# A change to a kernel

A Trainium2 kernel in raw Bass. Each change is traced through the code before it is run; then its result is given, and at the end why.

## The inputs

From the reference program:

~~~python
D_MODEL = 1024
BATCH = 1
SEQ = 256
DEPTH = 1
N_BRANCH = 4
BRANCH_WIDTH = 512
RWKV_HEADS = 8
RWKV_HEAD_DIM = BRANCH_WIDTH // RWKV_HEADS
RWKV_DECAY_RANK = 64
RWKV_ICL_RANK = 64
RWKV_VALUE_RANK = 32
RWKV_GATE_RANK = 128
RWKV_LNX_EPS = 64e-5
HGRN_HEADS = 4
HGRN_HEAD_DIM = BRANCH_WIDTH // HGRN_HEADS
MLSTM_HEADS = 4
MLSTM_HEAD_DIM = BRANCH_WIDTH // MLSTM_HEADS
CHUNK = 64
LRU_BLOCKS = 8
LRU_BLOCK_DIM = BRANCH_WIDTH // LRU_BLOCKS
LRU_C = 8.0
CONV_WIDTH = 4
N_EXPERTS = 32
TOP_K = 4
D_EXPERT = 1024
SWIGLU_LIMIT = 7.0
SWIGLU_ALPHA = 1.702
EXPERT_BLOCK = 128
D_PLE = 256
LN_EPS = 1e-5
NORM_EPS = 1e-6
DEEPNORM_ALPHA = (2 * DEPTH) ** 0.25
DEEPNORM_BETA = (8 * DEPTH) ** -0.25
RWKV_SPLITS = (BRANCH_WIDTH, BRANCH_WIDTH, BRANCH_WIDTH, RWKV_DECAY_RANK, RWKV_ICL_RANK, RWKV_GATE_RANK)
RWKV_COLS = 3 * BRANCH_WIDTH + RWKV_DECAY_RANK + RWKV_ICL_RANK + RWKV_GATE_RANK
HGRN_COLS = 4 * BRANCH_WIDTH
MLSTM_COLS = 4 * BRANCH_WIDTH + 2 * MLSTM_HEADS
def setup_inputs(seed=0):
    out = dict(first_inputs(seed))
    for name, value in second_inputs(seed + 1).items():
        if name != "x":
            out[name + "_2"] = value
    return out
def setup_inputs(seed=0):
    import zlib
    import numpy as np
    out = dict(_drawn_inputs(seed))
    spreads = {}
    factors = {'rwkv_w2': 4.174,
     'rwkv_a0': 3.367,
     'rwkv_k_k': 3.4,
     'rwkv_k_a': 3.491,
     'rwkv_lnx_g': 4.004,
     'rwkv_lnx_b': 6.003,
     'hgrn_norm_w': 3.9,
     'mlstm_conv_b': 5.312,
     'mlstm_i_bias': 200.0,
     'mlstm_norm_w': 3.444,
     'lru_bx': 22.247,
     'lru_ba': 37.956,
     'router_b': 2.779,
     'expert_b_gu': 8.0,
     'expert_b_down': 6.397,
     'ln2_b': 2.947,
     'norm_g_2': 3.534,
     'b_ada_2': 8.0,
     'pool_scale_2': 2.982}
    for name, (base, spread) in spreads.items():
        noise = np.random.default_rng([zlib.crc32(name.encode()), seed]).standard_normal(out[name].shape)
        drawn = base * np.exp(spread * noise) if base else spread * noise
        out[name] = jnp.asarray(drawn.astype(out[name].dtype))
    for name, factor in factors.items():
        out[name] = (out[name] * factor).astype(out[name].dtype)
    return out
~~~

## The kernel

This version passes the check below. Parts that the changes do not touch are left out, as marked.

~~~python
import numpy as np
import concourse.bass as bass
from concourse import mybir
from contextlib import ExitStack
F32 = mybir.dt.float32
I32 = mybir.dt.int32
ALU = mybir.AluOpType
ACT = mybir.ActivationFunctionType
AX = mybir.AxisListType
P = 128
T = 256
TT = T // P
D = 1024
KD = D // P
W = 512
KW = W // P
CH = 64
# ... lines 18 to 22 left out
CAP = 64
# ... lines 24 to 26 left out
GROUPS = 3
# ... lines 28 to 36 stand in the diff
NCONST = _place()
BKT = 384
def constants():
    c = np.zeros((P, NCONST), np.float32)
    s, t = np.arange(P)[:, None], np.arange(P)[None, :]
    def put(name, v):
        at, n = CONST[name]
        c[:, at:at + n] = np.broadcast_to(v, (P, n))
    put("ident", s == t)
# ... lines 46 to 62 stand in the diff
    nf = np.maximum(m, 1).astype(np.float32)
    large = 16 + (np.log(nf / np.float32(16)) / np.float32(np.log(2048 / 16)) * np.float32(16)).astype(np.int32)
    bucket = np.where(m < 16, m, np.minimum(large, 31))
    hot = (bucket[None, :] == np.arange(32)[:, None]) * 8.0 * (n >= 0)
    mask = np.zeros((24, BKT), np.float32)
# ... lines 68 to 70 left out
        mask[h] = np.where(ok, 0.0, NEG)
# ... lines 72 to 74 left out
    at = 0
# ... lines 76 to 102 left out
SMALL = ([f"x {i}" for i in range(4)] + ["vectors", "vectors2"]
         + ["D gx 0", "D gx 1", "D ga 0", "D ga 1"]
         + [f"ada {i}" for i in range(4)] + ["C row 0", "C row 1", "C col"] + [f"C S {h}" for h in range(4)]
# ... lines 106 to 122 stand in the diff
         + [f"{n} {h}" + s_ for h in range(HEADS) for n, s_ in (("T", " 0"), ("T", " 1"), ("T", " 2"), ("O", ""))]
# ... lines 124 to 128 left out
HIGH = RING + 3 * UNIT
# ... lines 130 to 135 left out
def small_no(name):
    return SMALL.index(name)
def build(nc, ins, consts, outs):
    stack = ExitStack()
    with stack:
        arena = stack.enter_context(nc.sbuf_tensor("arena", [P, ARENA], F32))
        proj_bank = [stack.enter_context(nc.psum_tensor(f"proj{i}", [P, 512], F32)) for i in range(4)]
# ... lines 143 to 145 left out
        def sig(name):
            if name not in signals:
                signals[name] = stack.enter_context(nc.semaphore(name.replace(" ", "_")))
            return signals[name]
        def room(at, *shape):
            n = int(np.prod(shape))
            v = arena[:, at:at + n]
            if len(shape) == 2:
                v = v.rearrange("p (a b) -> p a b", b=shape[1])
            if len(shape) == 3:
                v = v.rearrange("p (a b c) -> p a b c", b=shape[1], c=shape[2])
            return v
        def over(v, n):
            return v.unsqueeze(len(v.shape)).to_broadcast(list(v.shape) + [n])
        def along(v, n):
            return v.unsqueeze(1).to_broadcast([v.shape[0], n, v.shape[1]])
        at = 0
        CO = room(at, NCONST); at += NCONST
# ... lines 164 to 180 left out
        LOW = at
        assert LOW + 11790 <= RING, (LOW, RING)
        def c(name, lo=0, hi=None):
            a, n = CONST[name]
            return CO[:, a + lo:a + (n if hi is None else hi)]
        def pv(name, lo=0, hi=None):
            a, n = VEC[name]
            return PV[:, a + lo:a + (n if hi is None else hi)]
        ident = c("ident")
        at = HIGH
# ... lines 191 to 201 left out
        at = LOW
# ... lines 203 to 217 left out
        at = HIGH
# ... lines 219 to 234 left out
        at = LOW
# ... lines 236 to 242 stand in the diff
        S_all = room(LOW + 8 * (T + 1), 4, 256)
        at = HIGH
        norm = room(at + 4096, KW, T)
# ... lines 246 to 255 stand in the diff
        Ysq = room(sl[3], TT * 8, CH)
        tmpA = room(sl[2], KW, T)
# ... lines 258 to 260 left out
        at = LOW
# ... lines 262 to 300 left out
        at = LOW - 1024
# ... lines 302 to 305 left out
        at = SMALLS
# ... lines 307 to 319 left out
        at = LOW
# ... lines 321 to 326 left out
        at = HIGH
        HK = room(at, 24, T); at += 24 * T
# ... lines 329 to 334 left out
        pooled = room(HIGH + 2176, KW, T)
# ... lines 336 to 342 left out
        MERGED2 = MERGED
# ... lines 344 to 350 stand in the diff
        def unit_source(name):
# ... lines 352 to 416 left out
        def _(sp):
            def first_expert(u):
                sp.dma_start(expert_room(u), expert_unit(0, u)[0]).then_inc(sig(f"expert_in_{u}"), 16)
            sp.dma_start(XTOK, ins["x"][0].rearrange("(j p) d -> p j d", p=P)).then_inc(sig("x_loaded"), 16)
            for n, name in enumerate(UNITS):
                if n >= 3:
                    sp.wait_ge(*unit_used(UNITS[n - 3]))
                src, _ = unit_source(name)
                if n == 0:
                    sp.dma_start(weights(name)[:, :, 0:T], src[:, :, 0:T]).then_inc(sig("first_half"), 16)
                    sp.dma_start(weights(name)[:, :, T:W], src[:, :, T:W]).then_inc(sig("unit_in_0"), 16)
                    continue
                sp.dma_start(weights(name), src).then_inc(sig(f"unit_in_{n % 3}"), 16)
                if n == 2:
                    sp.dma_start(CO[:, P:], consts["consts"][:, P:]).then_inc(sig("const_loaded"), 16)
                if name == "Wb A":
# ... lines 433 to 439 stand in the diff
            sp.wait_ge(*unit_used("out 0"))
            first_expert(3)
            sp.wait_ge(*unit_used("out 1"))
            first_expert(4)
            sp.dma_start(PLEW[:, 0:4, :], ple_rows[:, 0:4, :]).then_inc(sig("ple_in"), 16)
            sp.wait_ge(sig("x1_done"), 2)
            sp.dma_start(PLEW[:, 4:8, :], ple_rows[:, 4:8, :]).then_inc(sig("ple_in"), 16)
            sp.wait_ge(*unit_used("pp"))
            first_expert(5)
            sp.wait_ge(sig("total_ready"), 1)
            n_steps = sp.value_load(total[0:1, 0:1], min_val=EXPERTS, max_val=EXPERTS * T // CAP)
            with sp.Fori(1, n_steps) as i:
                for u in range(6):
                    if u < 4:
                        sp.wait_ge(sig("gu_used"), 4 * i + (u - 3))
# ... lines 455 to 476 left out
            for j in range(TT):
                for half in range(2):
                    cols = slice(half * W, half * W + W)
# ... lines 480 to 483 left out
        def _(pool):
            pool.dma_start(ifb[0:4, 0:1], ins["mlstm_i_bias"].rearrange("a b -> b a")).then_inc(sig("ifb_loaded"), 16)
            pool.dma_start(ifb[0:4, 1:2], ins["mlstm_f_bias"].rearrange("a b -> b a")).then_inc(sig("ifb_loaded"), 16)
            for n, (lo, src) in enumerate(((0, ins["c_2"][0]), (8, ins["norm_g_2"][0]), (16, ins["b_ada_2"][0]))):
                cnt = 24 if n == 2 else 8
                pool.dma_start(PROW2[lo:lo + cnt, :], src.rearrange("(a b) -> a b", b=P)).then_inc(sig("prow2_loaded"), 16)
# ... lines 490 to 492 left out
            for t_, name in ((WX, "lru_wx"), (WAD, "lru_wa")):
                for odd in range(2):
                    pool.dma_start(t_[64 * odd:64 * odd + 64, :, 64 * odd:64 * odd + 64],
                                   ins[name][0, odd::2].rearrange("g i j -> i g j")).then_inc(sig("wx_loaded"), 16)
# ... lines 497 to 499 left out
            pool.wait_ge(sig("proj_full"), proj_no("A g 1") + 1)
# ... lines 501 to 509 stand in the diff
            pool.wait_ge(sig("merged"), 4)
            for dst, src in ((RW, ins["router_w"][0].rearrange("(k p) e -> p k e", p=P)),
# ... lines 512 to 515 left out
                pool.dma_start(dst, src).then_inc(sig("router_loaded"), 16)
# ... lines 517 to 522 stand in the diff
        @block.tensor
        def _(pe):
# ... lines 525 to 533 left out
            def small(name):
                n = small_no(name)
                if n >= 4:
                    pe.wait_ge(sig("small_out"), n - 3)
                return small_bank[n % 4]
# ... lines 539 to 686 left out
            for l in range(8):
# ... lines 688 to 700 left out
                if l < 7:
# ... lines 702 to 716 stand in the diff
                w = unit(what)
                b, m = divmod(quarter, 2)
# ... lines 719 to 751 left out
            for i in range(2):
                ps = small(f"A kk {i}")
                pe.matmul(ps[:, :], c("headsum"), bA[:, 2 * i:2 * i + 2, :], start=True, stop=True).then_inc(sig("small_full"), 1)
# ... lines 755 to 763 left out
            for i in range(2):
                ps = small(f"A bonus {i}")
# ... lines 766 to 779 stand in the diff
                w = unit(f"Wb {b}")
                ps = small(f"Wb {b} {i}")
                for m in range(2):
# ... lines 783 to 789 stand in the diff
                to_tokens(name, src)
            turned("B yT", tB2.rearrange("p a b -> p (a b)").rearrange("p (j n) -> p j n", j=TT), "B_normed")
# ... lines 792 to 794 left out
            to_tokens("Kt", kA)
# ... lines 796 to 804 stand in the diff
                    merge_quarter("C", 0)
                elif l == 2:
                    merge_quarter("C", 3)
                elif l == 3:
# ... lines 809 to 815 stand in the diff
                    product(f"D{l}", DTa, X, i)
# ... lines 817 to 820 left out
                elif l == 3:
# ... lines 822 to 828 stand in the diff
                    merge_quarter("C", 2)
                    pe.wait_ge(sig("table_loaded"), 48)
                    pe.matmul(small("bias")[0:24, 0:BKT], RELB, HOT, start=True, stop=True).then_inc(sig("small_full"), 1)
# ... lines 832 to 834 left out
                    gate_quarter("G B 1", 0)
# ... lines 836 to 847 stand in the diff
            merge_quarter("B", 2)
# ... lines 849 to 873 stand in the diff
                pe.wait_ge(sig("A_u"), ch + 1)
                ps = small(f"A S {ch}")
                for h in range(8):
                    ho = 64 * (h % 2)
# ... lines 878 to 881 left out
            def u_rows(ch):
                po = 64 * (ch % 2)
                pe.wait_ge(sig("A_state"), ch)
                for h in (0, 2, 4, 6, 1, 3, 5, 7):
                    ho = 64 * (h % 2)
                    if h < 2:
                        ps = small(f"A U {ch} {h}")
                    mm = pe.matmul(ps[po:po + 64, (h // 2) * CH:(h // 2 + 1) * CH], GT[ho:ho + 64, h // 2, ch * CH:ch * CH + CH],
# ... lines 890 to 912 stand in the diff
                ps = small(f"A yT {j}")
# ... lines 914 to 916 left out
            gate_quarter("G A 0", 0)
# ... lines 918 to 935 stand in the diff
            y_turned(1)
# ... lines 937 to 973 left out
            def embedding(i):
# ... lines 975 to 980 left out
                ps, lo = proj_bank[proj_no(f"pp {n}") % 4], quarter * T
# ... lines 982 to 1031 left out
            def scatter(tiles_=range(TT)):
                for j in tiles_:
                    for half in range(2):
                        lo = CAP * half
# ... lines 1036 to 1175 left out
            def scores(h):
                ho = 64 * (h % 2)
# ... lines 1178 to 1186 left out
            for h in range(HEADS):
# ... lines 1188 to 1200 left out
                pe.wait_ge(sig("small_out"), small_no(f"T {h} 2") + 1)
# ... lines 1202 to 1208 left out
            for i in range(2):
                ps = small(f"aT {i}")
                for m in range(2):
# ... lines 1212 to 1218 stand in the diff
                for m in range(2):
                    mm = pe.matmul(ps[:, m * T:m * T + T], POOLW[:, 2 * i + m, :], pooled[:, 2 * i + m, :], start=True, stop=True)
                mm.then_inc(sig("small_full"), 1)
            pe.wait_ge(sig("small_out"), small_no("aT 1") + 1)
# ... lines 1223 to 1236 left out
        def _(act):
            count = {}
            def do(ins_, s="act_chain"):
                count[s] = count.get(s, 0) + 1
                ins_.then_inc(sig(s), 1)
                act.wait_ge(sig(s), count[s])
# ... lines 1243 to 1344 left out
            def low_rank(nm, dst, bias):
                for i in range(2):
                    n = proj_no(f"A {nm} {i}")
                    act.wait_ge(sig("proj_full"), n + 1)
                    for m in range(2):
                        op = act.activation(dst[:, 2 * i + m, :], proj_bank[n % 4][:, m * T:m * T + T], ACT.Sigmoid,
                                            bias=pv(bias, 2 * i + m, 2 * i + m + 1))
# ... lines 1352 to 1496 left out
        def _(dve):
            count = {}
            def do(ins_, s="dve_chain"):
                count[s] = count.get(s, 0) + 1
                ins_.then_inc(sig(s), 1)
                dve.wait_ge(sig(s), count[s])
            def full(name):
                n = small_no(name)
                dve.wait_ge(sig("small_full"), n + 1)
                assert count.get("small_out", 0) == n, (name, n, count.get("small_out", 0))
                return small_bank[n % 4]
            def tiles(ps, n=T):
                return ps[:, :].rearrange("p (a b) -> p a b", b=n)
# ... lines 1510 to 1516 left out
                        do(TTn(m, tiles(ps), g, ALU.mult), "small_out")
                    else:
                        do(TTn(g, tiles(ps), g, ALU.mult), "small_out")
# ... lines 1520 to 1523 left out
                do(dve.tensor_copy(XT[:, 2 * g:2 * g + 2, :], tiles(full(f"x {g}"))), "small_out")
# ... lines 1525 to 1555 left out
            for nm, dst in (("gx", gx), ("ga", ga)):
                bias = "lru_bx" if nm == "gx" else "lru_ba"
                for i in range(2):
                    do(TTn(dst[:, 2 * i:2 * i + 2, :], tiles(full(f"D {nm} {i}")), over(pv(bias, 2 * i, 2 * i + 2), T), ALU.add), "small_out")
# ... lines 1560 to 1647 left out
                do(dve.tensor_copy(hC[:, 4 * j:4 * j + 4, :], tiles(full(f"C num {j}"), P)), "small_out")
            do(dve.tensor_copy(denC, full("C den")[:, 0:8]), "small_out")
# ... lines 1650 to 1667 left out
            def level(l):
# ... lines 1669 to 1683 left out
            def shifted(n):
                dve.wait_ge(sig("proj_out"), proj_no("A r 0") + n + 1)
                ms = slice(2 * n, 2 * n + 2)
# ... lines 1687 to 1690 left out
                do(TTn(aB[:, 4 * j:4 * j + 4, :], tiles(full(f"B diag {j}"), P), along(ident, 4), ALU.mult), "small_out")
# ... lines 1692 to 1694 left out
                    do(TTn(t_, tiles(full(f"B level {l} {j}"), P), along(c("level", l * P, l * P + P), 4), ALU.mult), "small_out")
# ... lines 1696 to 1705 left out
            do(dve.tensor_copy(aX, tiles(full("B cross"), P)), "small_out")
# ... lines 1707 to 1712 left out
                do(dve.tensor_copy(o2B[:, 4 * j:4 * j + 4, :], tiles(full(f"B o {j}"), P)), "small_out")
# ... lines 1714 to 1717 left out
                do(TS(norm[:, 2 * i:2 * i + 2, :], tiles(full(f"A kk {i}")), 1e-24, None, ALU.max), "small_out")
# ... lines 1719 to 1731 left out
            dve.wait_ge(sig("A_exps"), 2)
# ... lines 1733 to 1756 stand in the diff
                for m in range(2):
                    ct = 2 * i + m
                    do(STT(YT["B"][:, ct, :], ps[:, m * T:m * T + T], pv("hgrn_norm_w", ct, ct + 1), gB[:, ct, :], ALU.mult, ALU.mult),
                       "small_out" if m == 1 else "dve_chain")
# ... lines 1761 to 1780 stand in the diff
                    do(TTn(TAB, full("bias")[0:24, 0:BKT], TAB, ALU.add), "small_out")
# ... lines 1782 to 1785 left out
            do(TTn(gA, gA, over(pv("rwkv_lnx_g"), T), ALU.mult))
# ... lines 1787 to 1803 stand in the diff
            def u_rows(ch):
# ... lines 1805 to 1809 left out
                dve.nop().then_inc(sig("A_u"), 1)
            def state(ch):
# ... lines 1812 to 1816 left out
                else:
# ... lines 1818 to 1827 stand in the diff
                do(TS(stA[:, 1, hs], stA[:, 1, hs], 1.0 / CH, 64e-5, ALU.mult, ALU.add), "A_var")
# ... lines 1829 to 1832 left out
            def y_gated(j):
                ps = full(f"A yT {j}")
                dve.wait_ge(sig("table_stored"), 16)
                cols = slice(j * P, j * P + P)
                do(TTn(YT["A"][:, :, cols], tiles(ps, P), gA[:, :, cols], ALU.mult), "small_out")
# ... lines 1838 to 1853 stand in the diff
            y_gated(1)
# ... lines 1855 to 1865 left out
            def residual(j, half_):
                cols = slice(half_ * W, half_ * W + W)
# ... lines 1868 to 1871 left out
                    do(dve.tensor_copy(XT[:, 4 * g:4 * g + 4, j * P:j * P + P], tiles(full(f"x1 {j} {g}"), P)), "small_out")
# ... lines 1873 to 2008 left out
                do(dve.tensor_copy(gateB[:, i * W:i * W + W], full(f"gateB {i}")[:, :]), "small_out")
            do(dve.memset(u0[:, :, 0:16], 0.0))
            def maxima(h):
                for b, (gs, lo, n) in enumerate(((slice(0, 2), 0, T), (slice(2, 3), 2 * T, T), (slice(0, 3), 3 * T, P))):
                    k = proj_no(f"L {h} {b}")
                    dve.wait_ge(sig("proj_full"), k + 1)
                    bias = HK.rearrange("p (g h) c -> p g h c", g=GROUPS)[:, gs, h, T - n:T]
# ... lines 2016 to 2028 left out
                    do(dve.tensor_copy(PTr[:, 512 * b:512 * b + n], full(f"T {h} {b}")[:, 0:n]), "small_out")
# ... lines 2030 to 2034 left out
            dve.wait_ge(sig("zsig"), 1)
# ... lines 2036 to 2047 stand in the diff
            for i in range(2):
                do(dve.tensor_copy(attnT[:, 2 * i:2 * i + 2, :], tiles(full(f"aT {i}"))), "small_out")
# ... lines 2050 to 2063 left out
                    do(TTn(g if n else m, tiles(ps), g, ALU.mult), "small_out")
# ... lines 2065 to 2068 left out
            def last(j):
# ... lines 2070 to 2076 left out
                for half in range(2):
                    cols = slice(half * W, half * W + W)
# ... lines 2079 to 2081 left out
def kernel(**inputs):
# ... lines 2083 to 2087 left out
    arrays, ins, consts = {}, {}, {}
    for name, a in inputs.items():
        a = _np.ascontiguousarray(a)
        if not a.size or name in UNUSED:
            continue
# ... lines 2093 to 2099 stand in the diff
    build(nc, ins, consts, [out])
    r = _run(nc, [arrays], core_ids=[0])
    return r.results[0]["out"]
~~~

## The check

Each version is built for the chip and then run in the instruction-level simulator with its race detector on. The run must end, and the outputs must be finite and agree with the reference within bounds. A version can fail by a data race, a semaphore race, a deadlock, NaN or inf, wrong values, a read of memory that it has not written, or a refusal by the build. The simulator fills memory that was never written with NaN and refuses most reads of bytes that still belong to an earlier tile.

## Change 1, to the kernel above

~~~diff
--- before.py
+++ after.py
@@ -28,9 +28,9 @@
 CONST = {}
 def _place():
     at = 0
-    for name, n in (("ident", 128), ("headsum", 128), ("level", 7 * 128), ("strict64", 128), ("upper64", 128),
+    for name, n in (("ident", 128), ("headsum", 128), ("level", 7 * 128), ("strict64", 64), ("upper64", 64), ("eye64", 64),
                     ("upper", 128), ("strict", 128), ("ones", 256), ("eye32", 32), ("slot", 64), ("reset64", 256),
-                    ("poolcnt", 1024), ("headrow", 1024)):
+                    ("level64", 1024), ("headrow", 1024)):
         CONST[name] = (at, n)
         at += n
     return at
@@ -46,17 +46,23 @@
     put("headsum", s // CH == t // CH)
     put("level", np.concatenate([(s // (2 * h) == t // (2 * h)) & (s % (2 * h) < h) & (t % (2 * h) >= h)
                                  for h in (1, 2, 4, 8, 16, 32, 64)], 1))
-    put("strict64", (s // CH == t // CH) & (s < t))
-    put("upper64", (s // CH == t // CH) & (s <= t))
+    s64, t64 = s % CH, t[:, 0:CH]
+    put("strict64", s64 < t64)
+    put("upper64", s64 <= t64)
+    put("eye64", s64 == t64)
     put("upper", s <= t)
     put("strict", s < t)
     put("ones", 1.0)
     put("eye32", s % EXPERTS == np.arange(EXPERTS)[None, :])
     put("slot", np.arange(64)[None, :])
     put("reset64", (np.arange(256) % CH != 0)[None, :])
-    put("poolcnt", np.concatenate([1.0 / np.minimum(np.arange(T) + 1, w) for w in (2, 4, 8, 16)])[None, :])
+    at = CONST["level64"][0]
+    c[:, at:at + 6 * CH] = np.concatenate([(s64 // (2 * h) == t64 // (2 * h)) & (s64 % (2 * h) < h) & (t64 % (2 * h) >= h)
+                                           for h in (1, 2, 4, 8, 16, 32)], 1)
     put("headrow", np.arange(1024)[None, :] // P == s)
     return c
+def pool_counts():
+    return np.concatenate([1.0 / np.minimum(np.arange(T) + 1, w) for w in (2, 4, 8, 16)]).astype(np.float32)
 def bias_tables():
     n = 255 - np.arange(BKT)
     m = np.clip(n, 0, 255)
@@ -106,17 +112,17 @@
          + ["C num 0", "C num 1", "C den", "C yT 0", "C yT 1"]
          + [f"Wb D {i}" for i in range(4)]
          + ["B diag 0", "B diag 1"] + [f"B level {l} {j}" for l in range(7) for j in range(2)] + ["B cross"]
-         + ["B o 0", "B o 1", "A kk 0", "A kk 1"] + [f"A NT {i}" for i in range(4)]
-         + ["A bonus 0", "A bonus 1"] + [f"A X0 {i}" for i in range(4)] + ["B yT 0", "B yT 1"]
+         + ["B o 0", "B o 1", "A kk 0", "A kk 1"] + [f"A NT {i}" for i in range(2)]
+         + ["A bonus 0", "A bonus 1"] + [f"A X0 {i}" for i in range(2)] + ["B yT 0", "B yT 1"]
          + [x for l in range(1, 5) for x in
-            [f"A X{l} {i}" for i in range(4)] + ([f"Wb C {(0, 3)[l - 1]}"] if l < 3 else [])
-            + [f"A D{l} {i}" for i in range(4)] + (["Wb C 1"] if l == 1 else [])
-            + [f"A DT{l} {i}" for i in range(4)] + (["Wb C 2", "bias"] if l == 1 else [])]
-         + [f"A X5 {i}" for i in range(4)] + ["Wb B 0"] + [f"A AkT {i}" for i in range(4)] + ["Wb B 1"]
-         + [f"A DT5 {i}" for i in range(4)] + ["Wb B 2"] + [f"A RbT {i}" for i in range(4)]
-         + ["A W 0", "A W 1", "Wb B 3", "A RkT 0", "A RkT 1", "A GT 0", "A GT 1", "A RkT 2", "A RkT 3", "A U0 0", "A U0 1"]
-         + ["A S 0", "A U 1 0", "A U 1 1", "A S 1", "A Y 0", "A Y 1", "A U 2 0", "A U 2 1", "A S 2", "A U 3 0", "A U 3 1"]
-         + ["A Y 2", "A Y 3", "A yT 0", "A yT 1"]
+            [f"A X{l} {i}" for i in range(2)] + ([f"Wb C {(0, 3)[l - 1]}"] if l < 3 else [])
+            + [f"A D{l} {i}" for i in range(2)] + (["Wb C 1"] if l == 1 else [])
+            + [f"A DT{l} {i}" for i in range(2)] + (["Wb C 2", "bias"] if l == 1 else [])]
+         + [f"A X5 {i}" for i in range(2)] + ["Wb B 0"] + [f"A AkT {i}" for i in range(2)] + ["Wb B 1"]
+         + [f"A DT5 {i}" for i in range(2)] + ["Wb B 2"] + [f"A RbT {i}" for i in range(2)]
+         + ["A W 0", "A W 1", "Wb B 3", "A RkT 0", "A GT 0", "A GT 1", "A RkT 1", "A U0 0", "A U0 1"]
+         + ["A S 0", "A U 1 0", "A U 1 1", "A Z 0 0", "A Z 0 1", "A S 1", "A Y 0", "A U 2 0", "A U 2 1", "A S 2", "A U 3 0", "A U 3 1"]
+         + ["A Z 1 0", "A Z 1 1", "A Y 1", "A yT 0", "A yT 1"]
          + [f"Wb A {i}" for i in range(4)] + ["mix 0", "mix 1", "mix 2", "x1 0 0", "x1 0 1", "mix 3"]
          + ["logits 0", "x1 1 0", "x1 1 1", "logits 1", "rank", "gateT", "picked", "xg"]
          + ["ada rows 4", "ada rows 5", "ada 4", "ada 5", "h 0", "h 1", "gate8", "gateB 0", "gateB 1"]
@@ -236,7 +242,7 @@
         zA = room(at, 14, T + 1); zmix = zA[:, :, 1:T + 1]; at += 14 * (T + 1)
         dA = room(at, 14, T)
         sl = [at + 1024 * i for i in range(8)]
-        NTm = room(sl[0], 16, P)
+        NTm = room(sl[0], 16, CH)
         cumA, aA, kkA, bA, gA, bonusA, e1A, e2A = (room(s, KW, T) for s in sl)
         rA, kA, vA = zmix[:, 0:4], zmix[:, 4:8], zmix[:, 8:12]
         assert sl[7] + 1024 <= RING
@@ -246,10 +252,10 @@
         e3A = room(at + 5120, KW, T)
         Vt = room(at, TT, W); At = room(at + 1024, TT, W)
         Bt = room(at + 2048, TT, W); Kt = room(at + 3072, TT, W); at += 4096
-        DTa = room(at, 16, P); at += 2048
-        NT = room(at, 16, P); AkT = NT; at += 2048
-        Da = room(at, 16, P); RbT = Da; at += 2048
-        X = room(at, 16, P); WU = room(at, TT, W); Ut = room(at + 1024, TT, W); at += 2048
+        DTa = room(at, 16, CH); at += 2048
+        NT = room(at, 16, CH); AkT = NT; at += 2048
+        Da = room(at, 16, CH); RbT = Da; at += 2048
+        X = room(at, 16, CH); WU = room(at, TT, W); Ut = room(at + 1024, TT, W); at += 2048
         RkT = NTm
         GT = room(sl[7], KW, T)
         Ysum = room(sl[2], TT * 8, CH)
@@ -344,7 +350,7 @@
         fing = room(LOW + 2048, D)
         squares = SG.rearrange("p k t -> p (k t)").rearrange("p (j d) -> p j d", j=TT)
         def mat(j, h):
-            return 8 * j + 4 * (h % 2) + h // 2
+            return 8 * (h % 2) + 4 * j + h // 2
         def ring(n):
             return RING + (n % 3) * UNIT
         w_in = ins["w_in_first"]
@@ -433,7 +439,7 @@
                     sp.wait_ge(sig("small_full"), small_no("A U0 1") + 1)
                     first_expert(0)
                 if name == "out 1":
-                    sp.wait_ge(sig("small_full"), small_no("A Y 3") + 1)
+                    sp.wait_ge(sig("small_full"), small_no("A Y 1") + 1)
                     first_expert(1)
                     first_expert(2)
             ple_rows = ins["ple_gate_w"][0].rearrange("(k p) n -> p k n", p=P)
@@ -501,9 +507,9 @@
             for dst, src in ((RELB, ins["rel_bias_2"]), (HOT, consts["hot"]), (TAB, consts["mask"])):
                 pool.dma_start(dst, src).then_inc(sig("table_loaded"), 16)
             for l in range(2, 6):
-                pool.wait_ge(sig("NTm_early"), 8)
-                pool.wait_ge(sig("small_full"), small_no(f"A X{l - 1} 3") + 1)
-                pool.tensor_tensor(NTm, NT, along(c("level", l * P, l * P + P), 16), ALU.mult).then_inc(sig("NTm_ready"), 1)
+                pool.wait_ge(sig("NTm_early"), 4)
+                pool.wait_ge(sig("small_full"), small_no(f"A X{l - 1} 1") + 1)
+                pool.tensor_tensor(NTm, NT, along(c("level64", l * CH, l * CH + CH), 16), ALU.mult).then_inc(sig("NTm_ready"), 1)
             pool.wait_ge(sig("small_full"), small_no("Wb C 2") + 1)
             pool.dma_start(bcg, ins["ln1_g"][0].partition_broadcast(P)).then_inc(sig("ln1_loaded"), 16)
             pool.dma_start(bcb, ins["ln1_b"][0].partition_broadcast(P)).then_inc(sig("ln1_loaded"), 16)
@@ -517,6 +523,9 @@
             pool.wait_ge(sig("ple_full"), 16)
             pool.dma_start(ln2g, ins["ln2_g"][0].partition_broadcast(P)).then_inc(sig("ln2_loaded"), 16)
             pool.dma_start(ln2b, ins["ln2_b"][0].partition_broadcast(P)).then_inc(sig("ln2_loaded"), 16)
+            pool.wait_ge(sig("experts_done"), 2)
+            at_, n_ = CONST["level64"]
+            pool.dma_start(CO[:, at_:at_ + n_], consts["poolcnt"].partition_broadcast(P)).then_inc(sig("poolw_loaded"), 16)
             pool.wait_ge(sig("small_full"), small_no("O 7") + 1)
             pool.dma_start(POOLW, ins["pool_w_2"][0].rearrange("g c e -> c g e")).then_inc(sig("poolw_loaded"), 16)
             pool.dma_start(fing, ins["final_g_2"].partition_broadcast(P)).then_inc(sig("fing_loaded"), 16)
@@ -702,15 +711,19 @@
                     ones_channels(*fill[l])
             def head(v, h, lo, hi):
                 return v[64 * (h % 2):64 * (h % 2) + 64, h // 2, lo:hi]
-            def pair(name, lhs, rhs, i):
-                ps = small(f"A {name} {i}")
-                for m in range(4):
-                    j, h = i // 2, 2 * m + i % 2
-                    mm = pe.matmul(ps[:, m * P:m * P + P], head(lhs, h, j * P, j * P + P), head(rhs, h, j * P, j * P + P), start=True, stop=True)
-                mm.then_inc(sig("small_full"), 1)
-            def pairs(name, lhs, rhs, banks=range(4)):
-                for i in banks:
-                    pair(name, lhs, rhs, i)
+            def chunk(v, n, ch):
+                return v[CH * ch:CH * ch + CH, n, :]
+            def pairs(name, lhs, rhs, odds=range(2)):
+                banks = {odd: small(f"A {name} {odd}") for odd in odds}
+                for n in range(8):
+                    j, m = divmod(n, 4)
+                    for ch in range(2):
+                        for odd in odds:
+                            lo = j * P + CH * ch
+                            mm = pe.matmul(banks[odd][CH * ch:CH * ch + CH, n * CH:n * CH + CH], head(lhs, 2 * m + odd, lo, lo + CH),
+                                           head(rhs, 2 * m + odd, lo, lo + CH), start=True, stop=True)
+                            if n == 7 and ch == 1:
+                                mm.then_inc(sig("small_full"), 1)
             def copied(name, i):
                 pe.wait_ge(sig("small_out"), small_no(f"A {name} {i}") + 1)
             def gate_quarter(what, quarter):
@@ -766,14 +779,16 @@
                 pe.matmul(ps[:, :], c("headsum"), bonusA[:, 2 * i:2 * i + 2, :], start=True, stop=True).then_inc(sig("small_full"), 1)
             def product(name, lhs, rhs, i):
                 ps = small(f"A {name} {i}")
-                for m in range(4):
-                    n = 4 * i + m
-                    mm = pe.matmul(ps[:, m * P:m * P + P], lhs[:, n, :], rhs[:, n, :], start=True, stop=True)
+                for n in range(8):
+                    for ch in range(2):
+                        mm = pe.matmul(ps[CH * ch:CH * ch + CH, n * CH:n * CH + CH], chunk(lhs, 8 * i + n, ch), chunk(rhs, 8 * i + n, ch), start=True, stop=True)
                 mm.then_inc(sig("small_full"), 1)
             def turned_bank(name, v, i):
                 ps = small(f"A {name} {i}")
-                for m in range(4):
-                    mm = pe.transpose(ps[:, m * P:m * P + P], v[:, 4 * i + m, :], ident)
+                for n in range(8):
+                    for ch in range(2):
+                        lo = CH * ch
+                        mm = pe.matmul(ps[lo:lo + CH, n * CH:n * CH + CH], chunk(v, 8 * i + n, ch), ident[lo:lo + CH, lo:lo + CH], start=True, stop=True)
                 mm.then_inc(sig("small_full"), 1)
             def merge_quarter(b, i):
                 pe.wait_ge(sig(f"{b}_done"), 1)
@@ -783,7 +798,7 @@
                     for k in range(KW):
                         mm = pe.matmul(ps[:, m * T:m * T + T], w[:, k, (2 * i + m) * P:(2 * i + m + 1) * P], YT[b][:, k, :], start=k == 0, stop=k == KW - 1)
                 mm.then_inc(sig("small_full"), 1)
-            for i in range(4):
+            for i in range(TT):
                 pe.wait_ge(sig("NTm_early"), i + 1)
                 turned_bank("X0", NTm, i)
             for name, src in (("At", kkA), ("Bt", bA)):
@@ -796,9 +811,9 @@
             for l in range(1, 5):
                 if l > 1:
                     pe.wait_ge(sig("NTm_ready"), l - 1)
-                for i in range(4):
+                for i in range(TT):
                     if l == 1:
-                        pe.wait_ge(sig("NTm_early"), i + 5)
+                        pe.wait_ge(sig("NTm_early"), i + 3)
                     copied(f"X0" if l == 1 else f"D{l - 1}", i)
                     product(f"X{l}", NTm, Da, i)
                 if l == 1:
@@ -809,7 +824,7 @@
                     gate_quarter("G B 0", 2)
                 else:
                     gate_quarter("G B 1", 1)
-                for i in range(4):
+                for i in range(TT):
                     copied(f"X{l}", i)
                     if l > 1:
                         copied(f"DT{l - 1}", i)
@@ -822,7 +837,7 @@
                     gate_quarter("G B 0", 3)
                 else:
                     gate_quarter("G B 1", 2)
-                for i in range(4):
+                for i in range(TT):
                     copied(f"D{l}", i)
                     turned_bank(f"DT{l}", Da, i)
                 if l == 1:
@@ -836,12 +851,12 @@
                 else:
                     gate_quarter("G B 1", 3)
             pe.wait_ge(sig("NTm_ready"), 4)
-            for i in range(4):
+            for i in range(TT):
                 product("X5", NTm, Da, i)
             merge_quarter("B", 0)
             pairs("AkT", kA, kkA)
             merge_quarter("B", 1)
-            for i in range(4):
+            for i in range(TT):
                 copied("X5", i)
                 copied("DT4", i)
                 product("DT5", X, DTa, i)
@@ -849,25 +864,31 @@
             pe.wait_ge(sig("A_tilde"), 4)
             pairs("RbT", bA, rA)
             for j in range(TT):
-                copied("AkT", 2 * j + 1)
+                copied("AkT", 1)
                 ps = small(f"A W {j}")
                 for h in range(8):
-                    mm = pe.matmul(ps[:, h * CH:h * CH + CH], AkT[:, mat(j, h), :], Vt[:, j, h * CH:h * CH + CH], start=True, stop=True)
+                    for ch in range(2):
+                        rows_ = slice(CH * ch, CH * ch + CH)
+                        mm = pe.matmul(ps[rows_, h * CH:h * CH + CH], chunk(AkT, mat(j, h), ch), Vt[rows_, j, h * CH:h * CH + CH], start=True, stop=True)
                 mm.then_inc(sig("small_full"), 1)
             merge_quarter("B", 3)
-            pairs("RkT", kA, rA, (0, 1))
-            for j in range(TT):
-                copied("DT5", 2 * j + 1)
-                ps = small(f"A GT {j}")
-                for h in range(8):
-                    mm = pe.matmul(ps[64 * (h % 2):64 * (h % 2) + 64, (h // 2) * P:(h // 2 + 1) * P], At[:, j, h * CH:h * CH + CH], DTa[:, mat(j, h), :], start=True, stop=True)
+            pairs("RkT", kA, rA, (0,))
+            copied("DT5", 1)
+            for ch in range(2):
+                ps = small(f"A GT {ch}")
+                for j in range(TT):
+                    for h in range(8):
+                        ho, lo = 64 * (h % 2), (4 * j + h // 2) * CH
+                        mm = pe.matmul(ps[ho:ho + 64, lo:lo + CH], At[CH * ch:CH * ch + CH, j, h * CH:h * CH + CH], chunk(DTa, mat(j, h), ch), start=True, stop=True)
                 mm.then_inc(sig("small_full"), 1)
-            pairs("RkT", kA, rA, (2, 3))
+            pairs("RkT", kA, rA, (1,))
             for j in range(TT):
                 copied("W", j)
                 ps = small(f"A U0 {j}")
                 for h in range(8):
-                    mm = pe.matmul(ps[:, h * CH:h * CH + CH], DTa[:, mat(j, h), :], WU[:, j, h * CH:h * CH + CH], start=True, stop=True)
+                    for ch in range(2):
+                        rows_ = slice(CH * ch, CH * ch + CH)
+                        mm = pe.matmul(ps[rows_, h * CH:h * CH + CH], chunk(DTa, mat(j, h), ch), WU[rows_, j, h * CH:h * CH + CH], start=True, stop=True)
                 mm.then_inc(sig("small_full"), 1)
             def state(ch):
                 j, po = ch // 2, 64 * (ch % 2)
@@ -890,23 +911,31 @@
                                    S_all[ho:ho + 64, ch, (h // 2) * CH:(h // 2 + 1) * CH], start=True, stop=True)
                     if h > 5:
                         mm.then_inc(sig("small_full"), 1)
-            def rows_of_y(i):
-                j, odd = divmod(i, 2)
-                pe.wait_ge(sig("A_u"), 2 * j + 2)
-                copied("RbT", 2 * j + odd)
-                copied("RkT", 2 * j + odd)
-                ps = small(f"A Y {i}")
+            def y_of_states(j):
+                pe.wait_ge(sig("A_state"), 2 * j + 1)
+                banks = [small(f"A Z {j} {odd}") for odd in range(2)]
                 for pair_ in range(4):
-                    h = 2 * pair_ + odd
-                    o = ps[:, pair_ * CH:pair_ * CH + CH]
-                    pe.matmul(o, RbT[:, mat(j, h), :], Ut[:, j, h * CH:h * CH + CH], start=True, stop=False, skip_group_check=True)
-                    mm = pe.matmul(o, RkT[:, mat(j, h), :], Vt[:, j, h * CH:h * CH + CH], start=False, stop=True, skip_group_check=True)
+                    cols = slice(pair_ * CH, pair_ * CH + CH)
                     for cp in range(2):
                         ch = 2 * j + cp
-                        if ch > 0:
-                            mm = pe.matmul(ps[64 * cp:64 * cp + 64, pair_ * CH:pair_ * CH + CH], head(rA, h, ch * CH, ch * CH + CH),
-                                           S_all[64 * odd:64 * odd + 64, ch, pair_ * CH:pair_ * CH + CH], start=False, stop=True,
-                                           skip_group_check=True)
+                        for odd in range(2):
+                            if ch > 0:
+                                mm = pe.matmul(banks[odd][CH * cp:CH * cp + CH, cols], head(rA, 2 * pair_ + odd, ch * CH, ch * CH + CH),
+                                               S_all[64 * odd:64 * odd + 64, ch, cols], start=True, stop=True)
+                                if pair_ == 3 and cp == 1:
+                                    mm.then_inc(sig("small_full"), 1)
+            def rows_of_y(j):
+                pe.wait_ge(sig("A_u"), 2 * j + 2)
+                copied("RbT", 1)
+                copied("RkT", 1)
+                ps = small(f"A Y {j}")
+                for h in range(8):
+                    cols = slice(h * CH, h * CH + CH)
+                    for step, (lhs, rhs) in enumerate(((RbT, Ut), (RkT, Vt))):
+                        for cp in range(2):
+                            rows_ = slice(CH * cp, CH * cp + CH)
+                            mm = pe.matmul(ps[rows_, cols], chunk(lhs, mat(j, h), cp), rhs[rows_, j, cols],
+                                           start=step == 0, stop=step == 1, skip_group_check=True)
                 mm.then_inc(sig("small_full"), 1)
             def y_turned(j):
                 pe.wait_ge(sig("A_normed"), j + 1)
@@ -918,18 +947,18 @@
             state(0)
             gate_quarter("G A 0", 1)
             u_rows(1)
+            y_of_states(0)
             gate_quarter("G A 0", 2)
             state(1)
             rows_of_y(0)
-            rows_of_y(1)
             u_rows(2)
             gate_quarter("G A 0", 3)
             state(2)
             gate_quarter("G A 1", 0)
             u_rows(3)
+            y_of_states(1)
             gate_quarter("G A 1", 1)
-            rows_of_y(2)
-            rows_of_y(3)
+            rows_of_y(1)
             gate_quarter("G A 1", 2)
             y_turned(0)
             gate_quarter("G A 1", 3)
@@ -1212,7 +1241,7 @@
                     for j in range(TT):
                         mm = pe.transpose(ps[:, m * T + j * P:m * T + j * P + P], attn[:, j, (2 * i + m) * P:(2 * i + m + 1) * P], ident)
                 mm.then_inc(sig("small_full"), 1)
-            pe.wait_ge(sig("poolw_loaded"), 16)
+            pe.wait_ge(sig("poolw_loaded"), 32)
             pe.wait_ge(sig("pooled"), 1)
             for i in range(2):
                 ps = small(f"pool {i}")
@@ -1733,24 +1762,24 @@
             do(TTn(bA, bA, e2A, ALU.mult), "A_tilde")
             do(TTn(bonusA, rA, kA, ALU.mult))
             do(TTn(bonusA, bonusA, over(pv("rwkv_r_k"), T), ALU.mult), "A_rk")
-            def masked(name, dst, mask, banks=range(4)):
-                for i in banks:
-                    do(TTn(dst[:, 4 * i:4 * i + 4, :], tiles(full(f"A {name} {i}"), P), along(c(mask), 4), ALU.mult), "small_out")
+            def masked(name, dst, mask, tiles_=range(TT)):
+                for i in tiles_:
+                    do(TTn(dst[:, 8 * i:8 * i + 8, :], tiles(full(f"A {name} {i}"), CH), along(c(mask), 8), ALU.mult), "small_out")
             def level_mask(l):
-                return along(c("level", l * P, l * P + P), 4)
-            for i in range(4):
-                ms = slice(4 * i, 4 * i + 4)
-                ps = tiles(full(f"A NT {i}"), P)
+                return along(c("level64", l * CH, l * CH + CH), 8)
+            for i in range(TT):
+                ms = slice(8 * i, 8 * i + 8)
+                ps = tiles(full(f"A NT {i}"), CH)
                 do(TTn(NTm[:, ms, :], ps, level_mask(0), ALU.mult), "NTm_early")
-                do(TTn(NT[:, ms, :], ps, along(c("strict64"), 4), ALU.mult), "small_out")
+                do(TTn(NT[:, ms, :], ps, along(c("strict64"), 8), ALU.mult), "small_out")
             for i in range(2):
                 do(TTn(bonusA[:, 2 * i:2 * i + 2, :], tiles(full(f"A bonus {i}")), vA[:, 2 * i:2 * i + 2, :], ALU.mult), "small_out")
-            for i in range(4):
-                do(TTn(Da[:, 4 * i:4 * i + 4, :], tiles(full(f"A X0 {i}"), P), along(ident, 4), ALU.add), "small_out")
-            do(TTn(DTa, NTm, along(ident, 16), ALU.add))
+            for i in range(TT):
+                do(TTn(Da[:, 8 * i:8 * i + 8, :], tiles(full(f"A X0 {i}"), CH), along(c("eye64"), 8), ALU.add), "small_out")
+            do(TTn(DTa, NTm, along(c("eye64"), 16), ALU.add))
             do(TTn(kA, kA, e2A, ALU.mult), "A_tilde")
-            for i in range(4):
-                ms = slice(4 * i, 4 * i + 4)
+            for i in range(TT):
+                ms = slice(8 * i, 8 * i + 8)
                 do(TTn(NTm[:, ms, :], NT[:, ms, :], level_mask(1), ALU.mult), "NTm_early")
             for i in range(2):
                 ps = full(f"B yT {i}")
@@ -1761,20 +1790,20 @@
             dve.nop().then_inc(sig("B_done"), 1)
             do(TTn(rA, rA, e1A, ALU.mult), "A_tilde")
             def x_copied(l):
-                for i in range(4):
-                    do(dve.tensor_copy(X[:, 4 * i:4 * i + 4, :], tiles(full(f"A X{l} {i}"), P)), "small_out")
+                for i in range(TT):
+                    do(dve.tensor_copy(X[:, 8 * i:8 * i + 8, :], tiles(full(f"A X{l} {i}"), CH)), "small_out")
             for l in range(1, 5):
                 x_copied(l)
                 if l == 1:
                     merge("C", False, (0,))
                 elif l == 2:
                     merge("C", False, (3,))
-                for i in range(4):
-                    do(TTn(Da[:, 4 * i:4 * i + 4, :], tiles(full(f"A D{l} {i}"), P), Da[:, 4 * i:4 * i + 4, :], ALU.add), "small_out")
+                for i in range(TT):
+                    do(TTn(Da[:, 8 * i:8 * i + 8, :], tiles(full(f"A D{l} {i}"), CH), Da[:, 8 * i:8 * i + 8, :], ALU.add), "small_out")
                 if l == 1:
                     merge("C", False, (1,))
-                for i in range(4):
-                    do(dve.tensor_copy(DTa[:, 4 * i:4 * i + 4, :], tiles(full(f"A DT{l} {i}"), P)), "small_out")
+                for i in range(TT):
+                    do(dve.tensor_copy(DTa[:, 8 * i:8 * i + 8, :], tiles(full(f"A DT{l} {i}"), CH)), "small_out")
                 if l == 1:
                     merge("C", False, (2,))
                     dve.wait_ge(sig("table_loaded"), 48)
@@ -1787,17 +1816,19 @@
             merge("B", False, (0,))
             masked("AkT", AkT, "strict64")
             merge("B", False, (1,))
-            for i in range(4):
-                do(TTn(DTa[:, 4 * i:4 * i + 4, :], tiles(full(f"A DT5 {i}"), P), DTa[:, 4 * i:4 * i + 4, :], ALU.add), "small_out")
+            for i in range(TT):
+                do(TTn(DTa[:, 8 * i:8 * i + 8, :], tiles(full(f"A DT5 {i}"), CH), DTa[:, 8 * i:8 * i + 8, :], ALU.add), "small_out")
             merge("B", False, (2,))
             masked("RbT", RbT, "upper64")
             for j in range(TT):
                 do(dve.tensor_copy(WU[:, j, :], full(f"A W {j}")[:, :]), "small_out")
             merge("B", False, (3,))
-            masked("RkT", RkT, "upper64", (0, 1))
-            for j in range(TT):
-                do(dve.tensor_copy(GT[:, :, j * P:j * P + P], tiles(full(f"A GT {j}"), P)), "small_out")
-            masked("RkT", RkT, "upper64", (2, 3))
+            masked("RkT", RkT, "upper64", (0,))
+            for ch in range(2):
+                for j in range(TT):
+                    ps = full(f"A GT {ch}")[:, 4 * CH * j:4 * CH * j + 4 * CH].rearrange("p (a b) -> p a b", b=CH)
+                    do(dve.tensor_copy(GT[:, :, j * P + CH * ch:j * P + CH * ch + CH], ps), "small_out" if j else "dve_chain")
+            masked("RkT", RkT, "upper64", (1,))
             for j in range(TT):
                 do(dve.tensor_copy(Ut[:, j, :], full(f"A U0 {j}")[:, :]), "small_out")
             dve.nop().then_inc(sig("A_u"), 1)
@@ -1818,10 +1849,19 @@
                     do(TTn(s, ps, S_all[:, ch, :].rearrange("p (a b) -> p a b", b=CH), ALU.add), "small_out")
                     do(TTn(s, s, decay, ALU.mult))
                 dve.nop().then_inc(sig("A_state"), 1)
-            def rows_of_y(i):
-                j, odd = divmod(i, 2)
-                ps = full(f"A Y {i}")[:, 0:256].rearrange("p (a v) -> p a v", v=CH)
-                do(dve.tensor_copy(Ysum[:, 8 * j + odd:8 * j + 8:2, :], ps), "small_out")
+            def y_of_states(j):
+                rows_ = slice(0 if j else CH, P)
+                for odd in range(2):
+                    ps = full(f"A Z {j} {odd}")[rows_, 0:256].rearrange("p (a v) -> p a v", v=CH)
+                    do(dve.tensor_copy(Ysum[rows_, 8 * j + odd:8 * j + 8:2, :], ps), "small_out")
+            def rows_of_y(j):
+                y = Ysum[:, 8 * j:8 * j + 8, :]
+                ps = tiles(full(f"A Y {j}"), CH)
+                if j == 0:
+                    do(dve.tensor_copy(y[0:CH], ps[0:CH]))
+                    do(TTn(y[CH:P], ps[CH:P], y[CH:P], ALU.add), "small_out")
+                else:
+                    do(TTn(y, ps, y, ALU.add), "small_out")
             def y_centred(j):
                 hs = slice(8 * j, 8 * j + 8)
                 centre(Ysum[:, hs, :], Ysq[:, hs, :], stA[:, 0, hs], stA[:, 1, hs], CH, 64e-5)
@@ -1838,16 +1878,16 @@
                 do(TTn(YT["A"][:, :, cols], YT["A"][:, :, cols], bonusA[:, :, cols], ALU.add), "A_done")
             state(0)
             u_rows(1)
+            y_of_states(0)
             state(1)
             rows_of_y(0)
-            rows_of_y(1)
             u_rows(2)
             state(2)
             u_rows(3)
             y_centred(0)
+            y_of_states(1)
             y_normed(0)
-            rows_of_y(2)
-            rows_of_y(3)
+            rows_of_y(1)
             y_centred(1)
             y_gated(0)
             y_normed(1)
@@ -2036,12 +2076,13 @@
             do(TTn(attn, attn, zat, ALU.mult))
             do(TTn(attn, attn, zsig, ALU.mult), "attn_done")
             src = u0
+            dve.wait_ge(sig("poolw_loaded"), 16)
             for n in range(4):
                 w_, dst = 1 << n, (uA, uB)[n % 2]
                 do(TTn(dst[:, n:, w_:], src[:, n:, w_:], src[:, n:, 0:T + 16 - w_], ALU.add))
                 if n < 3:
                     do(dve.tensor_copy(dst[:, n:, 0:w_], src[:, n:, 0:w_]))
-                do(TTn(pooled[:, n, :], dst[:, n, 16:], c("poolcnt", n * T, n * T + T), ALU.mult))
+                do(TTn(pooled[:, n, :], dst[:, n, 16:], c("level64", n * T, n * T + T), ALU.mult))
                 do(TTn(pooled[:, n, :], pooled[:, n, :], u0[:, n, 16:], ALU.subtract))
                 src = dst
             dve.nop().then_inc(sig("pooled"), 1)
@@ -2093,7 +2134,7 @@
         arrays[f"in_{name}"] = a
         ins[name] = nc.dram_tensor(f"in_{name}", a.shape, _mybir.dt.from_np(a.dtype), kind="ExternalInput").ap()
     hot, mask = bias_tables()
-    for name, a in (("consts", constants()), ("hot", hot), ("mask", mask)):
+    for name, a in (("consts", constants()), ("hot", hot), ("mask", mask), ("poolcnt", pool_counts())):
         arrays[f"shape_{name}"] = a
         consts[name] = nc.dram_tensor(f"shape_{name}", a.shape, F32, kind="ExternalInput").ap()
     out = nc.dram_tensor("out", (1, T, D), F32, kind="ExternalOutput").ap()
~~~

### Trace

1. Hunks in order.
- `_place`: strict64 and upper64 shrink to 64 columns, eye64 (64) is added, and poolcnt becomes level64 (1024 columns).
- `constants`: new masks; `pool_counts()` becomes a separate DRAM array.
- `SMALL`: A-branch entries drop from four banks to two, with `A Z j odd` added.
- Rooms NTm, DTa, NT, Da and X become [16, 64].
- `mat` changes to 8*(h%2)+4j+h//2.
- SP waits `A Y 1` instead of `A Y 3`.
- Pool: NTm_early threshold 4; level64 masks; a new DMA of poolcnt into CO, on `poolw_loaded`.
- PE: `pairs`, `product`, `turned_bank`, W, GT, U0, `y_of_states` and `rows_of_y` work on 64x64 blocks; the `poolw_loaded` wait becomes 32.
- DVE: matching evictions, a new wait `poolw_loaded` 16, and pooled reads level64.
- `kernel`: the new DRAM input.

2. Constant sizes. The sum changes by 64+64+64 against 128+128, so NCONST falls by 64 and LOW falls by 64. The assertion `LOW + 11790 <= RING` only loosens. level64 fills 6*64 = 384 of its 1024 columns. Pool's highest slice, l=5, is 320:384, which is inside the filled part. Whether left-out lines use strict64 or upper64 at width 128 cannot be seen.

3. Block layout. `pairs` puts head 2m+odd, tile j, at column block n=4j+m of bank odd, rows 64*ch. `masked` stores bank i into dst[8i:8i+8], giving index 8*odd+4j+m. `mat(j,h)` yields the same number: j=1, h=5 gives 8+4+2=14, and the pair loop gives odd=1, m=2, n=6, so 14. The layout agrees.

4. Do different row tiles write one bank and quadrant together? The Trainium skill (PSUM page) says two TensorE writes from different row tiles of one tiling mode into one bank and quadrant collide.
- In `pairs`, the row tile is 64*odd and the bank is chosen by odd.
- In `product`, `turned_bank`, W and U0, row tile 64*ch writes only partitions 64*ch.
- GT has operands at rows 64*ch and uses bank ch.
- Z uses row tile 64*odd and bank odd.
- Y reads rows 64*cp and writes partitions 64*cp.

Each bank and quadrant sees one row tile per fill.

5. Accumulation in `rows_of_y`. For h=0: start on cp 0, start on cp 1, then two matmuls with start=False. The start clears bits in quadrants 0-1 for cp 0 and in 2-3 for cp 1. Head h finishes both steps before h+1 clears the same bank, so no partial sum is lost. The state term has moved to Z and is added on DVE.

6. Transpose by matmul: `chunk(v).T @ ident[lo:lo+CH, lo:lo+CH]`. Both operands start at partition lo, and the diagonal block of ident is the identity. Legal, and it yields the transpose.

7. Small-bank order. PE issues S0, U10, U11, Z00, Z01, S1, Y0, U20, U21, S2, U30, U31, Z10, Z11, Y1, yT0, yT1, matching SMALL. DVE evicts in that order, with `y_of_states(1)` after `u_rows(3)` and `y_centred(0)`. For GT, `full` is called twice per ch, but the j=0 copy counts on dve_chain, so small_out still equals n at the second call. The assertion holds. `small` asks only for the bank four entries back, so taking two at once makes no cycle.

8. NTm chain. DVE raises NTm_early twice in the first loop (1, 2) and twice in the second (3, 4). PE waits i+1, then i+3; Pool waits 4. The second loop rewrites NTm after `full("A X0 1")`, so PE's transposes have read it. Pool overwrites for l=2 after small_full passes A X1 1, and for l=5 after A X4 1; NTm_ready then reaches 4. AkT overwrites NT only after PE passed NTm_ready 4. Ordered throughout.

9. Z for j=0. cp=0 is skipped because ch=0, so only partitions 64:128 are written. DVE reads `slice(CH, P)`, columns 0:256, all written. `rows_of_y(0)` copies y[0:64] and adds on y[64:128]. For j=1, A_state >= 3 covers S_all[2] and S_all[3]. Head index 8j+odd+2*pair equals 8j+h. Values agree, with no unwritten read.

10. Room lifetimes. X is now 1024 words, the same bytes as WU; WU is written after `A W` is full, behind DT5's reads of X. Ysum overlays kkA and is now first written after `A U 1`, while kkA's last printed PE read is AkT, earlier on PE. These close on the small_full wait.

11. The new constant DMA. Pool waits `experts_done` 2, then issues poolcnt into CO level64 with `poolw_loaded` +16. Level64's last readers are Pool l=5 and DVE's level masks, far before the experts. The source is a DRAM AP through `.ap()`, and the destination is [128, 1024]. The increment lines of experts_done are left out.

12. Who can satisfy DVE's `dve.wait_ge(sig("poolw_loaded"), 16)`? Two DMAs raise that semaphore: poolcnt (+16), then POOLW (+16), issued after `pool.wait_ge(sig("small_full"), small_no("O 7") + 1)`. Pool does not wait for the first DMA's completion before the second. Does O 7 imply that poolcnt landed? The printed reader-side waits on this semaphore are DVE's own 16, after attn, and PE's 32, after the aT banks. Neither stands before O 7 on PE, so nothing printed orders poolcnt's completion before POOLW's issue.

13. Does DVE pass its wait before POOLW can be issued? The wait stands after the attention multiplies and `attn_done`, thus past the head outputs, and POOLW goes out as soon as O 7 is in PSUM. Both DMAs may be in flight at the wait. The Trainium skill (DMA page) says a semaphore counts up to 16 independent engine completions, and that two in-flight DMAs sharing one can make the lower threshold pass before the first has landed; being on one queue does not order completion. So 16 can be made of increments from both. The old code had one DMA and waited 16, which was unambiguous. PE's wait of 32 is sound.

14. Consequence. In practice poolcnt has a long interval in which to land, so numbers would likely be right; without a guaranteed wait the read of level64 is also formally unordered. The unsound thing is the partial threshold itself. The printed SP code keeps `first_half` apart from `unit_in_0` for two loads in flight together.

15. Weighing. The block rewrite, masks, layout, bank order and rooms all trace clean. The remaining fault is the shared `poolw_loaded`, met by DVE at 16 while a second unordered DMA may add to it. A race detector should report it whatever the timing. The forecast is a semaphore race; the doubt is whether an unseen line orders the two DMAs.

Verdict before the run: it fails with a semaphore race (chance of passing: 27 in 100).

### Result

The version failed with a semaphore race.

~~~text
SemaphoreRace: DVE (I-6625) waits for semaphore $143 poolw_loaded >= 16, which can be met by Pool (I-301) (incremented it to 16) and also by Pool (I-303) (incremented it to 32): on hardware the wait may pass after either.
~~~

## Trying a fix

Steps 12 and 13 found it: DVE's `poolw_loaded >= 16` can count increments of Pool I-301, the `poolcnt` load, and of I-303, the `POOLW` load. A repair must order I-303 after I-301's completion; a Pool wait for 16 does so without another semaphore.

~~~diff
--- before.py
+++ after.py
@@ -528,4 +528,5 @@
             pool.dma_start(CO[:, at_:at_ + n_], consts["poolcnt"].partition_broadcast(P)).then_inc(sig("poolw_loaded"), 16)
             pool.wait_ge(sig("small_full"), small_no("O 7") + 1)
+            pool.wait_ge(sig("poolw_loaded"), 16)
             pool.dma_start(POOLW, ins["pool_w_2"][0].rearrange("g c e -> c g e")).then_inc(sig("poolw_loaded"), 16)
             pool.dma_start(fing, ins["final_g_2"].partition_broadcast(P)).then_inc(sig("fing_loaded"), 16)
~~~

With the wait, `POOLW`'s increments come after all 16 of `poolcnt`'s, so DVE's threshold of 16 can only mean the first load and PE's 32 means both. The first DMA depends on nothing behind the new wait, so no cycle arises, and no semaphore or room is added. The remaining risk is a second fault in the rewritten blocks or in left-out readers, which the first report may have hidden; their printed lines trace clean. Chance of passing: 85 in 100.

The patched version passed the check.

The pass confirms that ordering the second load behind the first one's full count satisfies both thresholds, 16 on DVE and 32 on PE; the patched version was not run on a chip. The patch cures the fault and keeps the whole change. It gives up the overlap of the `poolcnt` and `POOLW` loads, and Pool's later loads, such as `fing`, also queue behind the wait. A separate semaphore at the `poolcnt` load would keep that overlap, with DVE waiting for 16 on it and PE's wait on `poolw_loaded` back at 16. So the try's statement that a repair must order I-303 after I-301's completion was too strict: separate semaphores, or issuing I-303 only after DVE has passed its wait, would also remove the race.

## Why change 1 failed

The deciding rule for a wait for at least a count: an increment that it did not count is safe when ordered after the wait, or after the increments that the wait counted. The `POOLW` load's was ordered after neither. Before the change `POOLW` was the one printed load on `poolw_loaded`, and PE's 16 was its full count. On a chip level64 could be read before the counts have landed, which the long interval makes unlikely.

The trace in hindsight. The forecast before the run was right. Steps 12 and 13 decided it and hold. The patched version rests on the second arm of the rule: DVE need not have passed its wait before the `POOLW` load goes out, since that load now starts only after the first one's increments.

Step 11 noted that the increments of `experts_done` are left out; the finding does not rest on them. The result settles step 15's doubt about an unseen ordering line, and the pass agrees with its reading that the block rewrite, masks, layout, bank order and rooms are clean.

To carry over. When a change adds a DMA onto an existing semaphore, check every wait below the new total: unless the second DMA is issued only after the first is known complete, or after that wait has passed, raise that wait to the new total or give each load its own semaphore.
